# A change to a kernel

A Trainium2 kernel in raw Bass. Each change is traced through the code before it is run; then its result is given, and at the end why.

## The inputs

From the reference program:

~~~python
D_MODEL = 1024
BATCH = 1
SEQ = 512
DEPTH = 2
N_MIXERS = 2
N_NSA_LAYERS = (DEPTH + N_MIXERS - 1) // N_MIXERS
N_DIFF_LAYERS = DEPTH // N_MIXERS
REL_BUCKETS = 32
REL_MAX_DIST = 128
N_BIAS_MAPS = 16
NSA_HEADS = 16
NSA_GROUPS = 4
NSA_HPG = NSA_HEADS // NSA_GROUPS
NSA_HEAD_DIM = D_MODEL // NSA_HEADS
NSA_WIDTH = NSA_HEADS * NSA_HEAD_DIM
NSA_KV = NSA_GROUPS * NSA_HEAD_DIM
CMP_BLOCK = 32
CMP_STRIDE = 16
CMP_HIDDEN = 2 * NSA_HEAD_DIM
SEL_BLOCK = 64
SEL_TOPK = 8
WINDOW = 512
NSA_QBLOCK = 64
NSA_SPLIT_SIZES = [NSA_WIDTH] + [NSA_KV] * 6 + [3 * NSA_HEADS, NSA_WIDTH]
NSA_IN = sum(NSA_SPLIT_SIZES)
DIFF_HEADS = 8
DIFF_HALF = D_MODEL // (2 * DIFF_HEADS)
DIFF_VDIM = 2 * DIFF_HALF
DIFF_WIDTH = DIFF_HEADS * DIFF_VDIM
DIFF_IN = 4 * DIFF_WIDTH
DIFF_QBLOCK = 128
NEG = -1e30
BIG = 1e9
EPS = 1e-6
N_A_LAYERS = DEPTH // 2
N_B_LAYERS = DEPTH - N_A_LAYERS
HEAD_DIM = 64
RWKV_HEADS = D_MODEL // HEAD_DIM
DECAY_LORA = 64
AAA_LORA = 64
GATE_LORA = 160
def setup_inputs(seed=0):
    out = dict(first_inputs(seed))
    for name, value in second_inputs(seed + 1).items():
        if name != "x":
            out[name + "_2"] = value
    return out
def setup_inputs(seed=0):
    import zlib
    import numpy as np
    out = dict(_drawn_inputs(seed))
    spreads = {}
    factors = {'w_decay1_2': 8.0, 'w_decay2_2': 8.0, 'gn_b_2': 5.724, 'sinks_2': 8.0, 'conv_b_2': 5.84}
    for name, (base, spread) in spreads.items():
        noise = np.random.default_rng([zlib.crc32(name.encode()), seed]).standard_normal(out[name].shape)
        drawn = base * np.exp(spread * noise) if base else spread * noise
        out[name] = __import__('jax').numpy.asarray(drawn.astype(out[name].dtype))
    for name, factor in factors.items():
        out[name] = (out[name] * factor).astype(out[name].dtype)
    return out
~~~

## The kernel

This version passes the check below. Parts that the changes do not touch are left out, as marked.

~~~python
from contextlib import ExitStack
import numpy as np
import concourse.bass as bass
from concourse import mybir
ALU = mybir.AluOpType
ACT = mybir.ActivationFunctionType
AX = mybir.AxisListType.X
F32 = mybir.dt.float32
BF16 = mybir.dt.bfloat16
F32R = mybir.dt.float32r
P = 128
T = 512
NT = T // P
D = 1024
KD = D // P
NEG = -1e30
EPS = 1e-6
HEADS, GROUPS, HPG, DH = 16, 4, 4, 64
# ... lines 19 to 21 left out
NCP = 32
CMP_K = CMP_BLOCK * DH // P
# ... lines 24 to 31 left out
BLK = 32
# ... lines 33 to 41 left out
    for part in range(3):
# ... lines 43 to 69 left out
V_SUBLN = 176
V_CONV = 184
N_VEC = V_CONV + 2 * 176
# ... lines 73 to 78 stand in the diff
        words = 52496
        self.arena_base = -(-nc.sbuf_base // 32) * 32
        ctx.enter_context(nc.sbuf_tensor("arena", [P, words], F32))
        self.buffers = 0
        self.words = words
        self.ps = ctx.enter_context(nc.psum_tensor("ps", [P, 8, 512], F32))
        self.at = 0
        self.x = self.take(NT, D)
        self.uT_at = self.at
        self.uT = self.take(KD, T)
# ... lines 89 to 96 stand in the diff
        self.post_g = self.take(D)
        self.stat_at = self.at
        self.stat = self.take(256)
# ... lines 100 to 105 left out
        self.ident = self.const[:, C_IDENT:C_IDENT + P]
        self.proj_ready = self.sem("proj_ready")
        self.proj_taken = self.sem("proj_taken")
        self.groups = 0
        self.raw_arrived = [self.sem(f"raw_arrived{r}") for r in range(self.RAW)]
# ... lines 111 to 113 left out
        self.loads = []
        self.splits = []
        self.hi_issued = self.lo_issued = 0
        self.slots_done = 0
        self.stage_done = self.sem("stage_done")
        self.dve_step = self.sem("dve_step")
        self.act_step = self.sem("act_step")
# ... lines 121 to 126 stand in the diff
        self.next_g_arrived = self.sem("next_g_arrived")
        self.norms = self.uhis = self.repeats = 0
# ... lines 129 to 143 stand in the diff
    def take(self, *shape, at=None):
        n = int(np.prod(shape))
        if at is None:
            at = self.at
            self.at += n + -n % 8
        assert at + n <= self.words, (at + n, self.words)
        self.buffers += 1
        v = self.nc.alloc_sbuf_tensor_at(f"buffer{self.buffers}", [P, n], F32, offset=self.arena_base + 4 * at)[:]
        if len(shape) == 2:
            v = v.rearrange("p (a b) -> p a b", a=shape[0])
        if len(shape) == 3:
            v = v.rearrange("p (a b c) -> p a b c", a=shape[0], b=shape[1])
        return v
    def take_r(self, name, a, b, at=None):
        if at is None:
            at = self.at
            self.at += a * b
        assert at + a * b <= self.words, (at + a * b, self.words)
        return self.nc.alloc_sbuf_tensor_at(name, [P, a, b], F32R, offset=self.arena_base + 4 * at)[:]
# ... lines 163 to 167 left out
    def release(self, ld, sem, value):
        self.loads[ld][4] = (sem, value)
    def release_slot(self, ld):
        self.slots_done += 1
        self.release(ld, self.slot_done, self.slots_done)
    def whole(self, ld):
        k, n = self.loads[ld][1:3]
# ... lines 175 to 181 stand in the diff
        pe.wait_ge(self.hi_ready, self.loads[ld][3] + 1)
    def wait_lo(self, pe, ld):
        pe.wait_ge(self.lo_ready, self.loads[ld][3] + 1)
    def fetch(self, sp, ld):
        src, k, n, _, _ = self.loads[ld]
        if ld >= self.RAW:
            _, _, _, part, release = self.loads[ld - self.RAW]
            if part is None:
                sp.wait_ge(*release)
            else:
                sp.wait_ge(self.lo_ready, part + 1)
        sp.dma_start(self.whole(ld)[0:src.shape[0]], src).then_inc(self.raw_arrived[ld % self.RAW], 16)
    def split_hi(self, act, upto):
        while self.hi_issued < len(self.splits) and self.splits[self.hi_issued] <= upto:
            part = self.hi_issued
# ... lines 197 to 205 stand in the diff
        while self.lo_issued < len(self.splits) and self.splits[self.lo_issued] <= upto:
            part = self.lo_issued
# ... lines 208 to 215 stand in the diff
        g = self.groups
        self.groups += n
        return g
    def warm_up(self):
# ... lines 220 to 229 stand in the diff
        if g >= 4:
            pe.wait_ge(self.proj_taken, g - 3)
class Steps:
    def __init__(self, eng, sem):
        self.eng, self.sem, self.n = eng, sem, 0
    def __call__(self, ins):
        self.n += 1
        ins.then_inc(self.sem, 1)
        self.eng.wait_ge(self.sem, self.n)
def w_cols(w, c0, n):
    return w.rearrange("(k p) m -> p k m", p=P)[:, :, c0:c0 + n]
def project_features(env, pe, ld, rhs, g, cols=P, ready=None):
# ... lines 242 to 249 left out
        nc.tensor.matmul(out, hi[:, k, :], rhs[0][:, k, :], start=(k == 0), stop=False)
        nc.tensor.matmul(out, hi[:, k, :], rhs[1][:, k, :], start=False, stop=False)
    env.wait_lo(pe, ld)
# ... lines 253 to 259 stand in the diff
    width = n // banks
    def out(i, b):
        return env.ps[:, 2 * i + b, :] if banks == 2 else env.ps[:, 4 + i, 0:n]
    def highs(index, i):
        hi = env.parts(lds[index])[0]
        for k in range(m):
            for part in range(2):
                for b in range(banks):
                    nc.tensor.matmul(out(i, b), lhs[part][:, index * m + k, i * P:(i + 1) * P],
                                     hi[:, k, b * width:(b + 1) * width],
                                     start=(index + k == 0 and part == 0), stop=False)
    def lows(index, i):
        lo = env.parts(lds[index])[1]
        for k in range(m):
            for b in range(banks):
                stop = index * m + k == kd - 1
                mm = nc.tensor.matmul(out(i, b), lhs[0][:, index * m + k, i * P:(i + 1) * P],
                                      lo[:, k, b * width:(b + 1) * width], start=False, stop=stop)
                if stop:
# ... lines 279 to 288 stand in the diff
        env.wait_lo(pe, lds[index])
# ... lines 290 to 302 stand in the diff
    for k in range(0, kd, m):
        lds.append(env.load(w_cols(w, c0, n)[:, k:k + m, :]))
        if k + m < kd:
# ... lines 306 to 309 left out
def load_features(env, w, c0, n, cols=P):
    out = []
    for c in range(c0, c0 + n, cols):
        ld = env.load(w_cols(w, c, cols))
# ... lines 314 to 319 left out
        self.env = env
# ... lines 321 to 328 left out
class Setup(Stage):
    def __init__(self, env):
        super().__init__(env)
        self.bias = env.take(HEADS, T, at=env.words - HEADS * T)
# ... lines 333 to 349 left out
        env, io, nc = self.env, self.env.io, self.env.nc
# ... lines 351 to 353 left out
        for part in range(3):
# ... lines 355 to 373 left out
    def tensor(self, pe):
        env, nc = self.env, self.env.nc
# ... lines 376 to 378 left out
        for n in range(6):
            size = [128, 56, 88, 88, 88, 88][n]
            tr = nc.tensor.transpose(env.ps[:, n // 4, (n % 4) * P:(n % 4) * P + size], self.rows[0:size, n, :],
# ... lines 382 to 384 left out
        env, nc = self.env, self.env.nc
# ... lines 386 to 394 left out
        env, nc = self.env, self.env.nc
# ... lines 396 to 404 left out
        for part in range(3):
# ... lines 406 to 415 left out
        env, nc = self.env, self.env.nc
# ... lines 417 to 424 left out
class Renorm:
    def __init__(self, env, g_row, u):
        self.env, self.g_row, self.u = env, g_row, u
        self.rms_n = env.norms - NT * env.repeats
        self.n, self.hi_n, self.g_n = env.norms, env.uhis, env.norms // NT + 1
# ... lines 430 to 432 left out
        self.un = env.big.rearrange("p (t d) -> p t d", t=NT)
        self.ssq, self.rms, self.rstd = env.stat[:, 0:4], env.stat[:, 4:8], env.stat[:, 8:12]
    def fetch(self, pool):
        env = self.env
# ... lines 437 to 453 stand in the diff
        for k in range(KD):
            tr = nc.tensor.transpose(env.ps[:, 2 * i + k // 4, (k % 4) * P:(k % 4 + 1) * P],
                                     self.un[:, i, k * P:(k + 1) * P], env.ident)
        tr.then_inc(env.un_turned, 1)
    def turned(self, i):
        return self.env.ps[:, 2 * i:2 * i + 2, :].rearrange("p b (k t) -> p (b k) t", t=P)
    def high(self, act, i):
        env, nc = self.env, self.env.nc
        act.wait_ge(env.un_turned, self.n + i + 1)
        nc.scalar.activation(self.u[0][:, :, i * P:(i + 1) * P], self.turned(i),
                             ACT.Copy).then_inc(env.uhi_ready if len(self.u) == 2 else env.uT_ready, 1)
    def low(self, dve, i):
        env, nc = self.env, self.env.nc
        if len(self.u) == 2:
            dve.wait_ge(env.uhi_ready, self.hi_n + i + 1)
            nc.vector.tensor_tensor(self.u[1][:, :, i * P:(i + 1) * P], self.turned(i),
                                    self.u[0][:, :, i * P:(i + 1) * P].bitcast(F32),
                                    ALU.subtract).then_inc(env.uT_ready, 1)
    def wait(self, pe):
        pe.wait_ge(self.env.uT_ready, self.n + NT)
class Norm(Stage):
    def __init__(self, env, g_row, u, x_arrived):
        super().__init__(env)
        self.norm, self.x_arrived = Renorm(env, g_row, u), x_arrived
    def gpsimd(self, pool, step):
        self.norm.fetch(pool)
# ... lines 480 to 493 stand in the diff
        for i in range(NT):
            self.norm.turn(pe, i)
        self.norm.wait(pe)
class NormAgain(Stage):
    def __init__(self, env, norm):
        super().__init__(env)
        self.norm = norm
# ... lines 501 to 506 left out
    def tensor(self, pe):
        for i in range(NT):
            self.norm.turn(pe, i)
        self.norm.wait(pe)
class Output(Stage):
    def __init__(self, env, w_out, g_row, oT, o=None, z=None, kd=KD, following=None):
        super().__init__(env)
# ... lines 514 to 616 stand in the diff
        self.m, self.setup = m, setup
        w = env.io["nsa_w_in"][0]
        width = GROUPS * DH
        self.q = load_features(env, w, 0, D)
# ... lines 621 to 630 left out
        env, nc = self.env, self.env.nc
        u = self.m.u
        for ld, g in self.q + self.kvc:
# ... lines 634 to 636 left out
        for keys, (lds, g) in self.branches:
# ... lines 638 to 640 left out
        ld, g = self.gates
        project_tokens(env, pe, [ld], u, g)
        for ld, g in self.z:
# ... lines 644 to 655 left out
    def scalar(self, act, step):
        env, nc, m = self.env, self.env.nc, self.m
        env.split_hi(act, self.q[0][0])
        for j, (ld, g) in enumerate(self.q):
            env.split_hi(act, ld + 1)
            act.wait_ge(env.proj_ready, g + 1)
            nc.scalar.activation(m.qT[:, j, :], env.bank(g), ACT.Copy, scale=DH ** -0.5).then_inc(env.proj_taken, 1)
        for j, (ld, g) in enumerate(self.kvc):
            env.split_hi(act, ld + 1)
            dst = (m.kcT, m.vcT)[j // 2]
            act.wait_ge(env.proj_ready, g + 1)
# ... lines 667 to 672 left out
        for (keys, (lds, g)), (kT, v) in zip(self.branches, ((m.ksT, m.vs), (m.kwT, m.vw))):
# ... lines 674 to 685 left out
        ld, g = self.gates
# ... lines 687 to 691 left out
        for k, (ld, g) in enumerate(self.z):
# ... lines 693 to 696 left out
class NsaCompress(Stage):
# ... lines 698 to 716 left out
    def tensor(self, pe):
        env, nc, m = self.env, self.env.nc, self.m
        pe.wait_ge(m.small_arrived, 16 * 5)
        for kv in range(2):
            tr = nc.tensor.transpose(env.ps[:, 4, kv * CMP_K:(kv + 1) * CMP_K], m.pe_rows[0:CMP_K, kv, :],
# ... lines 722 to 724 left out
        for kv, src in enumerate((m.kcT, m.vcT)):
            for k in range(CMP_K):
# ... lines 727 to 731 left out
                bias = nc.tensor.matmul(env.ps[:, 5, 2 * kv:2 * kv + 2],
# ... lines 733 to 746 left out
    def scalar(self, act, step):
        env, nc, m = self.env, self.env.nc, self.m
        act.wait_ge(self.hid_bias_taken, 1)
        for kv in range(2):
            act.wait_ge(self.hid_ready, kv + 1)
            nc.scalar.activation(m.hid[:, kv, 0:GROUPS * NC], env.ps[:, 6 + kv, 0:GROUPS * NC], ACT.Silu,
                                 bias=m.hid_bias[:, 2 * kv:2 * kv + 1]).then_inc(self.hid_taken, 1)
    def vector(self, dve, step):
        env, nc, m = self.env, self.env.nc, self.m
# ... lines 756 to 776 left out
        env, nc, m = self.env, self.env.nc, self.m
# ... lines 778 to 817 left out
        env, nc, m = self.env, self.env.nc, self.m
# ... lines 819 to 831 left out
        env, nc, m = self.env, self.env.nc, self.m
# ... lines 833 to 835 left out
        def take(i):
            dve.wait_ge(self.bias_ready, i + 1)
            if i >= 2:
                dve.wait_ge(self.p_ready, i - 1)
            nc.vector.tensor_copy(m.sc[:, i % 2, :], env.ps[:, 6, :]).then_inc(self.bias_taken, 1)
            dve.wait_ge(self.bias_taken, i + 1)
            dve.wait_ge(self.s_ready, i + 1)
            for odd in range(2):
                part = m.sc[:, i % 2, :].rearrange("p (h two c) -> p h two c", two=2, c=NCP)[:, :, odd, :]
                add = nc.vector.tensor_tensor(part, env.ps[:, 7 - 5 * odd, 0:256].rearrange("p (h c) -> p h c", c=NCP),
                                              part, ALU.add)
            add.then_inc(self.s_taken, 1)
            dve.wait_ge(self.s_taken, i + 1)
# ... lines 849 to 886 left out
        env, nc, m = self.env, self.env.nc, self.m
# ... lines 888 to 896 left out
        def turn(u):
            i = self.units[u][0]
            pe.wait_ge(self.p_ready, u + 1)
            if u >= 3:
                self.copied(pe, u - 3)
            for kt in range(i + 1):
                tr = nc.tensor.transpose(env.ps[:, 3 + u % 3, kt * P:(kt + 1) * P], m.p[:, u % 4, kt * P:(kt + 1) * P],
                                         env.ident)
            tr.then_inc(self.pT_ready, 1)
# ... lines 906 to 931 left out
        env, nc, m = self.env, self.env.nc, self.m
# ... lines 933 to 963 left out
        env, nc, m = self.env, self.env.nc, self.m
# ... lines 965 to 1004 left out
        def take(*shape):
            nonlocal at
            v = env.take(*shape, at=at)
            at += int(np.prod(shape))
            return v
        self.bias = bias
# ... lines 1011 to 1040 left out
        self.nmax, self.psum, self.scale = small(16), small(16), small(16)
# ... lines 1042 to 1045 left out
    def __init__(self, env, at=None):
        self.env, self.at = env, env.area if at is None else at
# ... lines 1048 to 1054 left out
        take = Area(env)
        self.bias = bias
        self.qT, self.kT, self.v = take(KD, T), take(KD, T), take(NT, D)
        self.u = [env.take_r("diff_u_hi", KD, T, at=env.uT_at), env.take_r("diff_u_lo", KD, T, at=take.at)]
        self.oT = [env.take_r("diff_o_hi", KD, T, at=env.area), env.take_r("diff_o_lo", KD, T, at=env.area + KD * T)]
# ... lines 1060 to 1066 left out
        self.nmax, self.psum, self.scale, self.inv = small(6), small(6), small(6), small(8)
# ... lines 1068 to 1085 left out
        env, u = self.env, self.m.u
        for ld, g in self.qk:
            project_features(env, pe, ld, u, g)
        lds, g = self.v
        project_tokens(env, pe, lds, u, g)
        for ld, g in self.z:
            project_features(env, pe, ld, u, g)
    def scalar(self, act, step):
        env, nc, m = self.env, self.env.nc, self.m
        env.split_hi(act, self.qk[0][0])
        for j, (ld, g) in enumerate(self.qk):
# ... lines 1097 to 1100 left out
        lds, g = self.v
# ... lines 1102 to 1106 left out
        for k, (ld, g) in enumerate(self.z):
# ... lines 1108 to 1136 left out
        env, nc, m = self.env, self.env.nc, self.m
# ... lines 1138 to 1146 left out
        def turn(u):
            i = self.units[u][0]
            pe.wait_ge(self.a_ready, u + 1)
            if u >= 2:
                pe.wait_ge(self.pT_copied, u - 1)
            for kt in range(i + 1):
                tr = nc.tensor.transpose(env.ps[:, 4 + u % 2, kt * P:(kt + 1) * P],
                                         m.p[:, 2 * (u % 3), kt * P:(kt + 1) * P], env.ident)
            tr.then_inc(self.pT_ready, 1)
# ... lines 1156 to 1174 left out
        env, nc, m = self.env, self.env.nc, self.m
# ... lines 1176 to 1195 left out
        env, nc, m = self.env, self.env.nc, self.m
# ... lines 1197 to 1217 left out
        def take(b):
            dve.wait_ge(self.pv_done, 4 * b + 4)
            nc.vector.tensor_tensor(
                m.o[:, self.units[4 * b][0], 512 * (b % 2):512 * (b % 2) + 512].rearrange("p (u d) -> p u d", d=P),
                env.ps[:, 6 + b % 2, :].rearrange("p (u d) -> p u d", d=P),
                m.inv[:, 4 * (b % 2):4 * (b % 2) + 4].unsqueeze(2).to_broadcast([P, 4, P]),
                ALU.mult).then_inc(self.o_taken, 1)
# ... lines 1225 to 1249 left out
        self.ms_ready, self.rstd_ready = env.sem("subln_ms"), env.sem("subln_rstd")
# ... lines 1251 to 1255 left out
        env, nc, m = self.env, self.env.nc, self.m
# ... lines 1257 to 1266 left out
class FfnUp(Stage):
# ... lines 1268 to 1271 left out
        self.lds = []
        self.g0 = env.groups
# ... lines 1274 to 1281 left out
        env, nc = self.env, self.env.nc
        for n, ld in enumerate(self.lds):
# ... lines 1284 to 1289 left out
    def scalar(self, act, step):
        env, nc, m = self.env, self.env.nc, self.m
# ... lines 1292 to 1300 left out
        for j in range(FT):
            for half in range(2):
# ... lines 1303 to 1308 left out
                nc.scalar.activation(m.conv[:, 2 * (j % 2) + half, :], env.bank(g), ACT.Identity,
                                     scale=self.col(2, half, j), bias=self.col(3, half, j)).then_inc(self.scaled, 1)
# ... lines 1311 to 1318 left out
    def vector(self, dve, step):
        env, nc, m = self.env, self.env.nc, self.m
# ... lines 1321 to 1325 left out
        def act_lo(j):
            dve.wait_ge(self.act_hi_ready, j + 1)
            nc.vector.tensor_tensor(m.act[1][:, j, :], m.gelu[:, j % 2, :], m.act[0][:, j, :].bitcast(F32),
                                    ALU.subtract).then_inc(self.act_done, 1)
        for j in range(FT):
            for half in range(2):
# ... lines 1332 to 1336 left out
                nc.vector.scalar_tensor_tensor(c[:, 2:T], env.bank(g)[:, 0:T - 2], self.col(0, half, j), c[:, 2:T],
                                               ALU.mult, ALU.add).then_inc(env.proj_taken, 1)
# ... lines 1339 to 1351 left out
        take = Area(env, env.big_at)
# ... lines 1353 to 1355 left out
        take = Area(env)
# ... lines 1357 to 1362 left out
        self.nmax, self.psum, self.esink, self.scale = take(16), take(16), take(16), take(16)
        self.o = env.big.rearrange("p (t d) -> p t d", t=NT)
class KvProject(Stage):
    def __init__(self, env, m, g_row):
        super().__init__(env)
        self.again = Renorm(env, g_row, m.u)
# ... lines 1369 to 1373 left out
    def tensor(self, pe):
        env = self.env
        for ld, g in self.keys:
            project_features(env, pe, ld, self.m.u, g)
        project_tokens(env, pe, self.values[0], self.m.u, self.values[1], elsewhere=len(self.keys))
    def gpsimd(self, pool, step):
        self.again.fetch(pool)
# ... lines 1381 to 1387 stand in the diff
        for j, (ld, g) in enumerate(self.keys):
            env.split_hi(act, ld + 1)
            act.wait_ge(env.proj_ready, g + 1)
# ... lines 1391 to 1394 left out
            cp.then_inc(env.proj_taken, 1)
        lds, g = self.values
        env.split_hi(act, lds[-1] + 1)
        for i in range(NT):
            act.wait_ge(env.proj_ready, g + i + 1)
            nc.scalar.activation(m.v[:, i, :], env.ps[:, 4 + i, 0:256], ACT.Copy).then_inc(env.proj_taken, 1)
        env.split_hi(act, lds[-1] + 2)
class SwaProject(Stage):
# ... lines 1403 to 1411 left out
        for ld, g in self.q:
            project_features(self.env, pe, ld, self.m.u, g)
    def scalar(self, act, step):
        env, nc = self.env, self.env.nc
        env.split_hi(act, self.q[0][0])
        for j, (ld, g) in enumerate(self.q):
            env.split_hi(act, ld + 1)
            act.wait_ge(env.proj_ready, g + 1)
# ... lines 1420 to 1422 left out
            cp.then_inc(env.proj_taken, 1)
# ... lines 1424 to 1429 left out
class SwaAttend(Attend):
# ... lines 1431 to 1435 left out
    def tensor(self, pe):
        env, nc, m = self.env, self.env.nc, self.m
# ... lines 1438 to 1446 left out
        def turn(u):
            i = self.units[u][0]
            pe.wait_ge(self.p_ready, u + 1)
            if u >= 3:
                pe.wait_ge(self.pT_copied, u - 2)
            for kt in range(1 + (i > 0)):
                tr = nc.tensor.transpose(env.ps[:, 3 + u % 3, kt * P:(kt + 1) * P], m.p[:, u % 3, kt * P:(kt + 1) * P],
                                         env.ident)
            tr.then_inc(self.pT_ready, 1)
# ... lines 1456 to 1473 left out
    def scalar(self, act, step):
        env, nc, m = self.env, self.env.nc, self.m
        n_units = len(self.units)
        def exp(u):
# ... lines 1478 to 1483 left out
            nc.scalar.activation(m.p[:, u % 3, 0:n], m.s[:, u % 3, 0:n], ACT.Exp, scale=-1.0,
                                 bias=m.nmax[:, u % 16:u % 16 + 1],
                                 accum_out=m.psum[:, u % 16:u % 16 + 1]).then_inc(self.p_ready, 1)
# ... lines 1487 to 1494 left out
    def vector(self, dve, step):
        env, nc, m = self.env, self.env.nc, self.m
        n_units = len(self.units)
        band = env.const[:, C_BAND:C_BAND + 2 * P]
        def bias(u):
# ... lines 1500 to 1513 left out
        def combine(b):
            at, h0 = 8 * (b % 2), 8 * (b % 2)
            dve.wait_ge(self.s_biased, 8 * b + 8)
            nc.vector.tensor_tensor(m.esink[:, at:at + 8], m.nmax[:, at:at + 8], m.sinks[:, h0:h0 + 8],
                                    ALU.add).then_inc(self.esum_ready, 1)
# ... lines 1519 to 1533 left out
class RwkvMemory:
    def __init__(self, env):
# ... lines 1536 to 1545 stand in the diff
        self.sg = take(2, T)
        self.mixes = [[env.take_r("mix0_hi", KD, T, at=env.big_at), env.take_r("mix0_lo", KD, T, at=slot(4))],
                      [env.take_r("mix1_hi", KD, T, at=slot(2)), env.take_r("mix1_lo", KD, T, at=slot(3))]]
        self.oT = [env.take_r("rwkv_o_hi", KD, T, at=env.uT_at), env.take_r("rwkv_o_lo", KD, T, at=slot(2))]
        self.z = self.decay
        core = Area(env, env.uT_at)
        self.ring = []
        for _ in range(2):
            ring = {"ab": core(4, P), "ak": core(4, P), "rs": core(8, P), "tok": core(2, 2, P)}
# ... lines 1555 to 1557 left out
        self.S = core(KD, DH)
# ... lines 1559 to 1564 left out
        take = Area(env, env.stat_at + 64)
# ... lines 1566 to 1579 left out
class RwkvProject(Stage):
# ... lines 1581 to 1599 left out
    def vector(self, dve, step):
        env, nc, m = self.env, self.env.nc, self.m
        step(nc.vector.tensor_scalar(m.xx[:, :, 0:1], env.uT[:, :, 0:1], -1.0, None, ALU.mult))
        def low(n, k):
            dve.wait_ge(self.mix_hi_ready, KD * n + k + 1)
            nc.vector.tensor_tensor(m.mixes[n % 2][1][:, k, :], env.pair_tmp[:, k % 2, :],
                                    m.mixes[n % 2][0][:, k, :].bitcast(F32), ALU.subtract).then_inc(self.mix_ready, 1)
# ... lines 1607 to 1622 left out
        env, nc, m = self.env, self.env.nc, self.m
        for n, lds in enumerate(([self.w1], self.k, [self.a1], self.r, self.g1)):
# ... lines 1625 to 1630 left out
        for (ld, g), hid in zip(self.second, (m.tanh_w, m.hid_a)):
# ... lines 1632 to 1636 left out
    def scalar(self, act, step):
        env, nc, m = self.env, self.env.nc, self.m
        def high(n, k):
            if n >= 2 and k == 0:
                act.wait_ge(env.proj_ready, self.last[n - 2] + 1)
            act.wait_ge(self.mixed, KD * n + k + 1)
            nc.scalar.activation(m.mixes[n % 2][0][:, k, :], env.pair_tmp[:, k % 2, :],
                                 ACT.Copy).then_inc(self.mix_hi_ready, 1)
        def take(entry, dst, func, rows=P):
            ld, g = entry
            env.split_hi(act, ld + 1)
            act.wait_ge(env.proj_ready, g + 1)
            nc.scalar.activation(dst, env.bank(g)[0:rows, :], func).then_inc(env.proj_taken, 1)
# ... lines 1650 to 1670 left out
        lds, g = self.v
# ... lines 1672 to 1677 left out
        for (ld, g), dst, col in zip(self.second, (m.decay, m.a), (V_B, V_B + 8)):
            for k in range(KD):
                act.wait_ge(env.proj_ready, g + k + 1)
                nc.scalar.activation(dst[:, k, :], env.bank(g + k), ACT.Sigmoid,
                                     bias=env.vec[:, col + k:col + k + 1]).then_inc(env.proj_taken, 1)
# ... lines 1683 to 1694 left out
        env, nc, m = self.env, self.env.nc, self.m
# ... lines 1696 to 1714 left out
        env, nc, m = self.env, self.env.nc, self.m
# ... lines 1716 to 1731 left out
        env, nc, m = self.env, self.env.nc, self.m
# ... lines 1733 to 1759 left out
        env, nc, m = self.env, self.env.nc, self.m
# ... lines 1761 to 1789 left out
        env, nc, m = self.env, self.env.nc, self.m
        c = DECAY_SCALE
        step(nc.scalar.activation(m.coef, m.mid, ACT.Exp, scale=-c))
        nc.scalar.activation(m.epos, m.mid, ACT.Exp, scale=c).then_inc(self.cols_ready, 1)
# ... lines 1794 to 1801 left out
        env, nc, m = self.env, self.env.nc, self.m
# ... lines 1803 to 1817 left out
class RwkvCore(Stage):
    QUADS = [(c, pr) for c in range(NT) for pr in range(KD // 2)]
    HALF = len(QUADS) // 2
# ... lines 1821 to 1835 left out
        first = ("ab", "ak", "T", "G2", "Z")
# ... lines 1837 to 1845 left out
        engines = {"dg": None, "ab": "A", "ak": "D", "T": "A", "Z": "A", "G2": "D", "Y": "A", "OFF": "A", "Ut": "A", "V": "D",
                   "Ub": "A", "WT": "A", "SA": "D", "y": "A", "S": "D"}
        self.at, self.num, count = {}, {}, {"A": 0, "D": 0}
        for index, key in enumerate(self.order):
# ... lines 1850 to 1862 left out
        for engine, n in self.num[key].items():
# ... lines 1864 to 1873 left out
        env, nc, m = self.env, self.env.nc, self.m
        mmul = nc.tensor.matmul
        for index, (name, n) in enumerate(self.order):
# ... lines 1877 to 1970 left out
        m, ps = self.m, self.banks(("dg", n))
# ... lines 1972 to 1979 left out
        env, nc, m = self.env, self.env.nc, self.m
# ... lines 1981 to 2033 left out
        env, nc, m = self.env, self.env.nc, self.m
# ... lines 2035 to 2083 left out
        for ring in self.m.ring:
# ... lines 2085 to 2130 left out
        self.lds = [env.load(g2[0:P].unsqueeze(1), split=False), env.load(g2[P:160].unsqueeze(1), split=False)]
# ... lines 2132 to 2140 left out
        def turn(i):
            if i >= 2:
                pe.wait_ge(self.y_copied, i - 1)
            for k in range(KD):
                tr = nc.tensor.transpose(env.ps[:, 4 + 2 * (i % 2) + k // 4, (k % 4) * P:(k % 4 + 1) * P],
                                         m.kk[:, k, i * P:(i + 1) * P], env.ident)
            tr.then_inc(self.y_turned, 1)
# ... lines 2148 to 2314 left out
~~~

## The check

Each version is built for the chip and then run in the instruction-level simulator with its race detector on. The run must end, and the outputs must be finite and agree with the reference within bounds. A version can fail by a data race, a semaphore race, a deadlock, NaN or inf, wrong values, a read of memory that it has not written, or a refusal by the build. The simulator fills memory that was never written with NaN and refuses most reads of bytes that still belong to an earlier tile.

## Change 1, to the kernel above

~~~diff
--- before.py
+++ after.py
@@ -73,6 +73,7 @@
 WARM_UP = 16
 class Env:
     RAW = 3
+    PARTS = 3
     SLOT = 1024
     def __init__(self, nc, ctx, io):
         self.nc, self.ctx, self.io = nc, ctx, io
@@ -89,8 +90,8 @@
         self.big_at = self.at
         self.big = self.take(NT * D)
         self.raw = self.take(self.RAW, self.SLOT)
-        self.part_hi = self.take_r("weights_hi", 2, self.SLOT)
-        self.part_lo = self.take_r("weights_lo", 2, self.SLOT)
+        self.part_hi = self.take_r("weights_hi", self.PARTS, self.SLOT)
+        self.part_lo = self.take_r("weights_lo", self.PARTS, self.SLOT)
         self.const = self.take(N_CONST)
         self.vec = self.take(N_VEC)
         self.post_g_at = self.at
@@ -121,6 +122,7 @@
         self.pool_step = self.sem("pool_step")
         self.rms_ready = self.sem("rms_ready")
         self.un_ready = self.sem("un_ready")
+        self.rstd_ready = self.sem("rstd_ready")
         self.un_turned = self.sem("un_turned")
         self.uhi_ready = self.sem("uhi_ready")
         self.uT_ready = self.sem("uT_ready")
@@ -129,15 +131,14 @@
         self.next_g = self.pair_tmp.rearrange("p a b -> p (a b)")
         self.eps, self.sqrt_junk = self.stat[:, 12:13], self.stat[:, 13:14]
         self.tr_ready = self.sem("tr_ready")
-        self.oT_ready = self.sem("oT_ready")
+        self.oT_even_ready, self.oT_odd_ready = self.sem("oT_even_ready"), self.sem("oT_odd_ready")
         self.otmp_ready, self.oT_hi_ready = self.sem("otmp_ready"), self.sem("oT_hi_ready")
         self.yrms_ready = self.sem("yrms_ready")
         self.g_arrived = self.sem("g_arrived")
         self.outs = 0
         self.trs = 0
-        self.ots = 0
+        self.ots = self.otmps = 0
         self.stored = self.sem("stored")
-        self.x_edge_added = self.sem("x_edge_added")
         self.x_added = self.sem("x_added")
     def sem(self, name):
         return self.ctx.enter_context(self.nc.semaphore(name))
@@ -175,7 +176,7 @@
         return self.raw[:, ld % self.RAW, 0:k * n].rearrange("p (k n) -> p k n", k=k)
     def parts(self, ld):
         k, n, part = self.loads[ld][1:4]
-        return [ring[:, part % 2, 0:k * n].rearrange("p (k n) -> p k n", k=k) for ring in (self.part_hi, self.part_lo)]
+        return [ring[:, part % self.PARTS, 0:k * n].rearrange("p (k n) -> p k n", k=k) for ring in (self.part_hi, self.part_lo)]
     def wait_whole(self, eng, ld):
         eng.wait_ge(self.raw_arrived[ld % self.RAW], 16 * (ld // self.RAW + 1))
     def wait_hi(self, pe, ld):
@@ -197,9 +198,9 @@
             ld = self.splits[part]
             n = self.loads[ld][1] * self.loads[ld][2]
             self.wait_whole(act, ld)
-            if part >= 2:
-                act.wait_ge(*self.loads[self.splits[part - 2]][4])
-            self.nc.scalar.activation(self.part_hi[:, part % 2, 0:n], self.raw[:, ld % self.RAW, 0:n],
+            if part >= self.PARTS:
+                act.wait_ge(*self.loads[self.splits[part - self.PARTS]][4])
+            self.nc.scalar.activation(self.part_hi[:, part % self.PARTS, 0:n], self.raw[:, ld % self.RAW, 0:n],
                                       ACT.Copy).then_inc(self.hi_ready, 1)
             self.hi_issued += 1
     def split_lo(self, pool, upto):
@@ -208,8 +209,8 @@
             ld = self.splits[part]
             n = self.loads[ld][1] * self.loads[ld][2]
             pool.wait_ge(self.hi_ready, part + 1)
-            self.nc.gpsimd.tensor_tensor(self.part_lo[:, part % 2, 0:n], self.raw[:, ld % self.RAW, 0:n],
-                                         self.part_hi[:, part % 2, 0:n].bitcast(F32),
+            self.nc.gpsimd.tensor_tensor(self.part_lo[:, part % self.PARTS, 0:n], self.raw[:, ld % self.RAW, 0:n],
+                                         self.part_hi[:, part % self.PARTS, 0:n].bitcast(F32),
                                          ALU.subtract).then_inc(self.lo_ready, 1)
             self.lo_issued += 1
     def group(self, n=1):
@@ -220,10 +221,7 @@
         for _ in range(WARM_UP):
             self.nc.tensor.matmul(self.ps[:, 7, :], self.hot[:, 0:P], self.hot[:, 0:512], start=True, stop=True)
     def wait_x(self, eng, n, i):
-        if i in (0, NT - 1):
-            eng.wait_ge(self.x_edge_added, 2 * n + 1 + (i > 0))
-        else:
-            eng.wait_ge(self.x_added, (NT - 2) * n + i)
+        eng.wait_ge(self.x_added, NT * n + i + 1)
     def bank(self, g):
         return self.ps[:, g % 4, :]
     def wait_bank(self, pe, g):
@@ -253,7 +251,7 @@
     for k in range(KD):
         mm = nc.tensor.matmul(out, lo[:, k, :], rhs[0][:, k, :], start=False, stop=(k == KD - 1))
     mm.then_inc(env.proj_ready, 1)
-def project_tokens(env, pe, lds, lhs, g, kd=KD, elsewhere=0):
+def project_tokens(env, pe, lds, lhs, g, kd=KD, elsewhere=0, turns=None, ending=None):
     nc = env.nc
     m, n = env.loads[lds[0]][1:3]
     banks = -(-n // 512)
@@ -279,10 +277,31 @@
                     mm.then_inc(env.proj_ready, 1)
         if i == NT - 1 and index < len(lds) - 1:
             mm.then_inc(env.slot_done, 1)
+    def both(index, i):
+        env.wait_lo(pe, lds[index])
+        highs(index, i)
+        lows(index, i)
     if g > elsewhere:
         pe.wait_ge(env.proj_taken, g - elsewhere)
-    apart = len(lds) - 2 if banks == 2 else len(lds)
-    for index in range(apart):
+    first, apart = 0, len(lds) - env.PARTS if banks == 2 else len(lds)
+    if turns:
+        first = 3
+        turns.turn(pe, 0)
+        turns.turn(pe, 1)
+        k = 2
+        for index, i in ((0, 0), (0, 1), (0, 2), (1, 0), (1, 1), (1, 2), (2, 0),
+                         (0, 3), (1, 3), (2, 1), (2, 2), (2, 3)):
+            if i == 0:
+                turns.wait_turned(pe, index)
+            if (index, i) == (0, 3):
+                turns.wait_banks(pe)
+            both(index, i)
+            if k < KD:
+                turns.turn(pe, k)
+                k += 1
+    for index in range(first, apart):
+        if turns:
+            turns.wait_turned(pe, index)
         env.wait_hi(pe, lds[index])
         for i in range(NT):
             highs(index, i)
@@ -290,13 +309,13 @@
         for i in range(NT):
             lows(index, i)
     if apart < len(lds):
-        a, b = apart, apart + 1
-        env.wait_lo(pe, lds[a])
-        for index, i in ((a, 0), (a, 1), (a, 2), (b, 0), (a, 3), (b, 1), (b, 2), (b, 3)):
-            if (index, i) == (b, 0):
-                env.wait_lo(pe, lds[b])
-            highs(index, i)
-            lows(index, i)
+        a, b, c = range(apart, len(lds))
+        if turns:
+            turns.wait_turned(pe, c)
+        for index, i in ((a, 0), (b, 0), (a, 1), (c, 0), (b, 1), (c, 1), (a, 2), (b, 2), (c, 2), (a, 3), (b, 3), (c, 3)):
+            both(index, i)
+            if ending and (index, i) == (b, 3):
+                ending()
 def load_tokens(env, w, c0, n, kd=KD):
     m = env.SLOT // n
     lds = []
@@ -437,17 +456,26 @@
         pool.dma_start(env.next_g, self.g_row.partition_broadcast(P)).then_inc(env.next_g_arrived, 16)
     def square(self, act, step, i):
         env, nc = self.env, self.env.nc
-        step(nc.scalar.activation(self.un[:, i, :], env.x[:, i, :], ACT.Square, accum_out=self.ssq[:, i:i + 1]))
+        step(nc.scalar.activation(env.uT[:, :, i * P:(i + 1) * P], env.x[:, i, :].rearrange("p (k t) -> p k t", t=P),
+                                  ACT.Square, accum_out=self.ssq[:, i:i + 1]))
         nc.scalar.activation(self.rms[:, i:i + 1], self.ssq[:, i:i + 1], ACT.Sqrt, scale=1.0 / D,
                              bias=env.eps).then_inc(env.rms_ready, 1)
-    def scale(self, dve, step, i, again=False):
+    def scale(self, dve, i):
         env, nc = self.env, self.env.nc
-        if not again:
-            dve.wait_ge(env.rms_ready, self.rms_n + i + 1)
-            step(nc.vector.reciprocal(self.rstd[:, i:i + 1], self.rms[:, i:i + 1]))
         dve.wait_ge(env.next_g_arrived, 16 * self.g_n)
         nc.vector.scalar_tensor_tensor(self.un[:, i, :], env.x[:, i, :], self.rstd[:, i:i + 1], env.next_g,
                                        ALU.mult, ALU.mult).then_inc(env.un_ready, 1)
+    def gain(self, dve, i):
+        env, nc = self.env, self.env.nc
+        dve.wait_ge(env.next_g_arrived, 16 * self.g_n)
+        nc.vector.tensor_tensor(self.un[:, i, :], env.x[:, i, :], env.next_g, ALU.mult)
+    def invert(self, dve, i):
+        dve.wait_ge(self.env.rms_ready, self.rms_n + i + 1)
+        self.env.nc.vector.reciprocal(self.rstd[:, i:i + 1], self.rms[:, i:i + 1]).then_inc(self.env.rstd_ready, 1)
+    def unit(self, act, i):
+        act.wait_ge(self.env.rstd_ready, self.rms_n + i + 1)
+        self.env.nc.scalar.activation(self.un[:, i, :], self.un[:, i, :], ACT.Copy,
+                                      scale=self.rstd[:, i:i + 1]).then_inc(self.env.un_ready, 1)
     def turn(self, pe, i):
         env, nc = self.env, self.env.nc
         pe.wait_ge(env.un_ready, self.n + i + 1)
@@ -480,14 +508,18 @@
         self.env.split_lo(pool, 1)
     def scalar(self, act, step):
         act.wait_ge(self.x_arrived, 16)
+        self.norm.square(act, step, 0)
         for i in range(NT):
-            self.norm.square(act, step, i)
+            if i + 1 < NT:
+                self.norm.square(act, step, i + 1)
+            self.norm.unit(act, i)
         self.env.split_hi(act, 1)
         for i in range(NT):
             self.norm.high(act, i)
     def vector(self, dve, step):
         for i in range(NT):
-            self.norm.scale(dve, step, i)
+            self.norm.gain(dve, i)
+            self.norm.invert(dve, i)
         for i in range(NT):
             self.norm.low(dve, i)
     def tensor(self, pe):
@@ -514,103 +546,148 @@
         self.o, self.oT, self.kd, self.g_row, self.z = o, oT, kd, g_row, z
         self.n = env.outs
         env.outs += 1
-        self.ot0, self.tr0 = env.ots, env.trs
+        self.ot0, self.tmp0 = env.ots, env.otmps
         if o is not None:
             env.ots += KD
-            env.trs += KD
+        if z is not None:
+            env.otmps += KD
         self.lds, self.g0 = load_tokens(env, w_out, 0, D, kd)
         self.y = env.big.rearrange("p (t d) -> p t d", t=NT)
         self.ssq, self.rms, self.rstd = env.stat[:, 16:20], env.stat[:, 20:24], env.stat[:, 24:28]
         self.tmp = env.pair_tmp
         self.norm = Renorm(env, *following) if following else None
+    def wait_turned(self, eng, k):
+        eng.wait_ge((self.env.oT_even_ready, self.env.oT_odd_ready)[k % 2], self.ot0 // 2 + k // 2 + 1)
+    def wait_banks(self, pe):
+        if self.z is not None:
+            pe.wait_ge(self.env.otmp_ready, self.tmp0 + KD)
+        else:
+            self.wait_turned(pe, KD - 2)
+            self.wait_turned(pe, KD - 1)
+    def turn(self, pe, k):
+        env, nc = self.env, self.env.nc
+        if k >= 2:
+            if self.z is not None:
+                pe.wait_ge(env.otmp_ready, self.tmp0 + k - 1)
+            else:
+                self.wait_turned(pe, k - 2)
+        for t in range(NT):
+            tr = nc.tensor.transpose(env.ps[:, 6 + k % 2, t * P:(t + 1) * P],
+                                     self.o[:, t, k * P:(k + 1) * P], env.ident)
+        tr.then_inc(env.tr_ready, 1)
+    def turned(self, k):
+        return self.tmp[:, k % 2, :] if self.z is not None else self.env.ps[:, 6 + k % 2, :]
     def tensor(self, pe):
-        env, nc = self.env, self.env.nc
-        if self.o is not None:
-            for k in range(KD):
-                if k >= 2:
-                    pe.wait_ge(env.otmp_ready, self.ot0 + k - 1)
-                for t in range(NT):
-                    tr = nc.tensor.transpose(env.ps[:, 6 + k % 2, t * P:(t + 1) * P],
-                                             self.o[:, t, k * P:(k + 1) * P], env.ident)
-                tr.then_inc(env.tr_ready, 1)
-            pe.wait_ge(env.oT_ready, self.ot0 + KD)
-        project_tokens(env, pe, self.lds, self.oT, self.g0, self.kd)
+        env = self.env
+        turns = self if self.o is not None else None
+        ending = (lambda: self.norm.turn(pe, 0)) if self.norm else None
+        project_tokens(env, pe, self.lds, self.oT, self.g0, self.kd, turns=turns, ending=ending)
         if self.norm:
-            for i in range(NT):
+            for i in range(1, NT):
                 self.norm.turn(pe, i)
             self.norm.wait(pe)
     def scalar(self, act, step):
         env, nc = self.env, self.env.nc
         env.split_hi(act, self.lds[0])
         for k in range(KD if self.o is not None else 0):
-            act.wait_ge(env.otmp_ready, self.ot0 + k + 1)
-            nc.scalar.activation(self.oT[0][:, k, :], self.tmp[:, k % 2, :], ACT.Copy).then_inc(env.oT_hi_ready, 1)
+            if self.z is not None:
+                act.wait_ge(env.otmp_ready, self.tmp0 + k + 1)
+            else:
+                act.wait_ge(env.tr_ready, self.ot0 + k + 1)
+            nc.scalar.activation(self.oT[0][:, k, :], self.turned(k), ACT.Copy).then_inc(env.oT_hi_ready, 1)
+            if k in (1, 3):
+                env.split_hi(act, self.lds[(k + 1) // 2])
         env.split_hi(act, self.lds[-1])
         nc.scalar.activation(env.sqrt_junk, env.eps, ACT.Sqrt)
-        for i in range(NT + 3):
-            if i < NT:
-                act.wait_ge(env.proj_ready, self.g0 + 2 * i + 2)
-                step(nc.scalar.activation(self.y[:, i, :].rearrange("p (b n) -> p b n", b=2),
-                                          env.ps[:, 2 * i:2 * i + 2, :], ACT.Square,
-                                          accum_out=self.ssq[:, i:i + 1]))
-                nc.scalar.activation(self.rms[:, i:i + 1], self.ssq[:, i:i + 1], ACT.Sqrt, scale=1.0 / D,
-                                     bias=env.eps).then_inc(env.yrms_ready, 1)
-            if self.norm and 1 <= i <= NT:
-                env.wait_x(act, self.n, i - 1)
-                self.norm.square(act, step, i - 1)
-            if self.norm and i >= 3:
-                self.norm.high(act, i - 3)
-                env.split_hi(act, self.lds[-1] + min(i - 2, 2))
+        def square(i):
+            act.wait_ge(env.proj_ready, self.g0 + 2 * i + 2)
+            step(nc.scalar.activation(self.y[:, i, :].rearrange("p (b n) -> p b n", b=2),
+                                      env.ps[:, 2 * i:2 * i + 2, :], ACT.Square,
+                                      accum_out=self.ssq[:, i:i + 1]))
+            nc.scalar.activation(self.rms[:, i:i + 1], self.ssq[:, i:i + 1], ACT.Sqrt, scale=1.0 / D,
+                                 bias=env.eps).then_inc(env.yrms_ready, 1)
+        def square_x(i):
+            env.wait_x(act, self.n, i)
+            self.norm.square(act, step, i)
+        square(0)
+        square(1)
+        if self.norm:
+            square_x(0)
+            self.norm.unit(act, 0)
+        square(2)
+        if self.norm:
+            square_x(1)
+            self.norm.high(act, 0)
+            self.norm.unit(act, 1)
+        square(3)
+        if self.norm:
+            square_x(2)
+            self.norm.high(act, 1)
+            self.norm.unit(act, 2)
+            square_x(3)
+            env.split_hi(act, self.lds[-1] + 1)
+            self.norm.high(act, 2)
+            self.norm.unit(act, 3)
+            env.split_hi(act, self.lds[-1] + 2)
+            self.norm.high(act, 3)
     def gpsimd(self, pool, step):
         env = self.env
         pool.dma_start(env.post_g, self.g_row.partition_broadcast(P)).then_inc(env.g_arrived, 16)
+        if self.o is not None and self.z is not None:
+            env.split_lo(pool, self.lds[0])
+            for k in range(1, KD, 2):
+                pool.wait_ge(env.oT_hi_ready, self.ot0 + k + 1)
+                env.nc.gpsimd.tensor_tensor(self.oT[1][:, k, :], self.tmp[:, k % 2, :], self.oT[0][:, k, :].bitcast(F32),
+                                            ALU.subtract).then_inc(env.oT_odd_ready, 1)
+                if k <= 3:
+                    env.split_lo(pool, self.lds[(k + 1) // 2])
         if self.norm:
             env.split_lo(pool, self.lds[0])
             if self.o is not None:
-                pool.wait_ge(env.oT_ready, self.ot0 + KD)
+                self.wait_turned(pool, KD - 2)
             self.norm.fetch(pool)
-        env.split_lo(pool, self.lds[-1])
-        for i in range(1, NT - 1):
-            pool.wait_ge(env.proj_taken, self.g0 + 2 * i + 2)
-            env.nc.gpsimd.tensor_tensor(env.x[:, i, :], env.x[:, i, :], self.y[:, i, :],
-                                        ALU.add).then_inc(env.x_added, 1)
-        env.split_lo(pool, self.lds[-1] + 2)
+        env.split_lo(pool, self.lds[-1] + 2 if self.norm else self.lds[-1])
     def vector(self, dve, step):
         env, nc = self.env, self.env.nc
         for k in range(KD if self.o is not None else 0):
-            tr, tmp = env.ps[:, 6 + k % 2, :], self.tmp[:, k % 2, :]
-            dve.wait_ge(env.tr_ready, self.tr0 + k + 1)
-            if k >= 2:
-                dve.wait_ge(env.oT_ready, self.ot0 + k - 1)
+            tr = env.ps[:, 6 + k % 2, :]
             if self.z is not None:
-                nc.vector.tensor_tensor(tmp, tr, self.z[:, k, :], ALU.mult).then_inc(env.otmp_ready, 1)
+                dve.wait_ge(env.tr_ready, self.ot0 + k + 1)
+                if k >= 2:
+                    self.wait_turned(dve, k - 2)
+                nc.vector.tensor_tensor(self.tmp[:, k % 2, :], tr, self.z[:, k, :], ALU.mult).then_inc(env.otmp_ready, 1)
+                if k % 2:
+                    self.low(dve, k - 1)
             else:
-                nc.vector.tensor_copy(tmp, tr).then_inc(env.otmp_ready, 1)
-            if k:
-                self.low(dve, k - 1)
-        if self.o is not None:
-            self.low(dve, KD - 1)
+                self.low(dve, k)
         dve.wait_ge(env.g_arrived, 16 * (self.n + 1))
-        for i in range(NT + 3):
-            if i < NT:
-                dve.wait_ge(env.yrms_ready, NT * self.n + i + 1)
-                step(nc.vector.reciprocal(self.rstd[:, i:i + 1], self.rms[:, i:i + 1]))
-                y = self.y[:, i, :]
-                nc.vector.scalar_tensor_tensor(y, env.ps[:, 2 * i:2 * i + 2, :].rearrange("p b n -> p (b n)"),
-                                               self.rstd[:, i:i + 1], env.post_g, ALU.mult,
-                                               ALU.mult).then_inc(env.proj_taken, 2)
-            if i in (0, NT - 1):
-                dve.wait_ge(env.proj_taken, self.g0 + 2 * i + 2)
-                nc.vector.tensor_tensor(env.x[:, i, :], env.x[:, i, :], y, ALU.add).then_inc(env.x_edge_added, 1)
-            if self.norm and 1 <= i <= NT:
-                self.norm.scale(dve, step, i - 1)
-            if self.norm and i >= 3:
-                self.norm.low(dve, i - 3)
+        def add(i):
+            dve.wait_ge(env.yrms_ready, NT * self.n + i + 1)
+            step(nc.vector.reciprocal(self.rstd[:, i:i + 1], self.rms[:, i:i + 1]))
+            step(nc.vector.scalar_tensor_tensor(self.y[:, i, :], env.ps[:, 2 * i:2 * i + 2, :].rearrange("p b n -> p (b n)"),
+                                                self.rstd[:, i:i + 1], env.post_g, ALU.mult, ALU.mult))
+            nc.vector.tensor_tensor(env.x[:, i, :], env.x[:, i, :], self.y[:, i, :], ALU.add).then_inc(env.x_added, 1)
+        add(0)
+        if self.norm:
+            dve.wait_ge(env.x_added, NT * self.n + 1)
+            self.norm.gain(dve, 0)
+        for i in range(1, NT):
+            add(i)
+            if self.norm:
+                self.norm.invert(dve, i - 1)
+                dve.wait_ge(env.x_added, NT * self.n + i + 1)
+                self.norm.gain(dve, i)
+                if i >= 2:
+                    self.norm.low(dve, i - 2)
+        if self.norm:
+            self.norm.invert(dve, NT - 1)
+            self.norm.low(dve, NT - 2)
+            self.norm.low(dve, NT - 1)
     def low(self, dve, k):
         env = self.env
         dve.wait_ge(env.oT_hi_ready, self.ot0 + k + 1)
-        env.nc.vector.tensor_tensor(self.oT[1][:, k, :], self.tmp[:, k % 2, :], self.oT[0][:, k, :].bitcast(F32),
-                                    ALU.subtract).then_inc(env.oT_ready, 1)
+        env.nc.vector.tensor_tensor(self.oT[1][:, k, :], self.turned(k), self.oT[0][:, k, :].bitcast(F32),
+                                    ALU.subtract).then_inc((env.oT_even_ready, env.oT_odd_ready)[k % 2], 1)
 class NsaProject(Stage):
     def __init__(self, env, m, setup):
         super().__init__(env)
@@ -1381,7 +1458,7 @@
         self.env.split_lo(pool, self.values[0][-1] + 2)
     def vector(self, dve, step):
         for i in range(NT):
-            self.again.scale(dve, step, i, again=True)
+            self.again.scale(dve, i)
     def scalar(self, act, step):
         env, nc, m = self.env, self.env.nc, self.m
         env.split_hi(act, self.keys[0][0])
@@ -1536,10 +1613,10 @@
         slot = lambda n: env.area + n * KD * T
         take = Area(env)
         self.r, self.k, self.a = take(KD, T), take(KD, T), take(KD, T)
-        both = take(2, 2 * KD * T)
-        self.rhs = both[:, :, 0:KD * T].rearrange("p a (k t) -> p a k t", k=KD)
+        both = take(3, KD * T)
+        self.rhs = both[:, 0:3:2, :].rearrange("p a (k t) -> p a k t", k=KD)
         self.decay, self.kk = self.rhs[:, 0], self.rhs[:, 1]
-        self.v = both[:, 0, KD * T:2 * KD * T].rearrange("p (t d) -> p t d", t=NT)
+        self.v = both[:, 1, :].rearrange("p (t d) -> p t d", t=NT)
         take.at = slot(6)
         self.xx = self.kk
         self.tanh_w, self.hid_a = take(T), take(T)
~~~

### Trace

1. The hunks in order.
- `PARTS = 3`: `part_hi` and `part_lo` go from 2 to 3 slots of 1024 words. `parts`, `split_hi` and `split_lo` index by it.
- New semaphores are `rstd_ready`, `oT_even_ready`, `oT_odd_ready`; `x_edge_added` goes, and `otmps` is a new counter.
- `wait_x` uses only `x_added`, at `NT * n + i + 1`.
- `project_tokens` gains `turns` and `ending`, and its tail takes three slots.
- `Renorm`: `square` writes its junk to `env.uT`; `gain`, `invert` and `unit` split the old `scale`.
- `Norm` uses these.
- `Output` is rewritten: transposes through banks 6 and 7 between projections, odd low parts on GpSimd when `z` exists, residual adds all on VectorE.
- `KvProject.vector` drops two arguments.
- `RwkvMemory` packs `both` into 3 blocks of 4096 words, formerly 4.

2. Space. The weight rings grow by 2 × 1024 words = 8 KiB per partition, and the RWKV block gives back 4096 words. `N_CONST` and several memories are in lines left out, so no total can be formed. In RWKV, `both[:, 0:3:2, :]` picks blocks 0 and 2 and `v` is block 1. These are disjoint, and 3 + 3 blocks end at `slot(6)`, which agrees with `take.at = slot(6)`.

3. Ring of three. Part 3 reuses slot 0 and waits for the release of part 0. In `Output` with kd = 8, `m = 1024 // 1024 = 1` gives 8 loads and `apart = 5`. With turns, indices 0, 1, 2 are interleaved, then 3 and 4 run whole, then a, b, c = 5, 6, 7. `slot_done` rises at (0,3), (1,3), (2,3), 3, 4, (5,3), (6,3), which is the order of the releases. For kd = 22, `apart` is 19 and the order is again by index.

4. Norm. Does `unit(0)` read `un` before `gain(0)` has written it? `gain` has no increment, but `invert` follows it on VectorE and carries `.then_inc(self.env.rstd_ready, 1)`. VectorE is a strict FIFO queue, and the Trainium skill (VectorE: DVE Perf Modes) says the next op does not start until the pipe empties, while warning that this is no visibility fence for a same-engine read. Here the reader is ScalarE, behind a semaphore raised by a later op, and `unit` waits for `rms_n + i + 1`. `square` reads x and writes `uT`, not `un`, so the write-write conflict with `gain` is gone.

5. Turns, with `z`. PE runs turn 0, turn 1, then (0,0). That needs the low part of k = 0, which VectorE does after its k = 1 product; `tr_ready` reaches 2 before this, so it proceeds. Turn 2 waits `otmp_ready >= tmp0 + 1`. (1,0) needs GpSimd's k = 1 and `split_lo(lds[1])`; ScalarE splits `lds[1]` after k = 1, so that closes. (2,0) comes after turn 7; GpSimd splits `lds[2]` after k = 3, which depends on turn 3, issued after (0,1). No cycle.
Banks 6 and 7 are also token tile 3's output: `turns.wait_banks(pe)` before (0,3) asks for all 8 products, which read those banks. The tmp slot of k is rewritten only after `wait_turned(dve, k - 2)`, whose increment follows the high read.

6. Tail. PE order is (a,0), (b,0), (a,1), (c,0), (b,1), (c,1), (a,2), (b,2), (c,2), (a,3), (b,3), `ending`, (c,3). `ending` turns tile 0 into banks 0 and 1 and waits for `un_ready`. ScalarE reaches `unit(0)` after `square(0)`, `square(1)` and `square_x(0)`; these need tokens 0 and 1 of c, already issued. `unit(0)` needs `invert(0)`, placed after `add(1)`, which needs only `square(1)`. No cycle, and `add(0)` has read banks 0 and 1 by then.

7. Do `square_x(0)` and `high(0)` overwrite `rwkv_o_hi`, at `uT_at`, while (c,3) reads it? The matmul takes `lhs[part][:, index * m + k, i * P:(i + 1) * P]`, columns 384 to 511 for i = 3; the writes hit columns 0 to 127. They are disjoint. Placement of the FFN's operands is left out.

8. `y` and `un` share `big`. `gain(i)` overwrites y[i] only after `dve.wait_ge(env.x_added, ...)`, so the add has read it.

9. Removed waits and increments in `Output.vector`. The old scaling instruction carried `ALU.mult).then_inc(env.proj_taken, 2)`, four times, so 8 per `Output`. The new one is `step(nc.vector.scalar_tensor_tensor(...))`, and `Steps.__call__` raises only the step semaphore, with `ins.then_inc(self.sem, 1)`. The next instruction raises `x_added`. Is `proj_taken` raised elsewhere in the new `Output`? `scalar` raises `yrms_ready`, `rms_ready` and norm semaphores; `gpsimd` lost its `proj_taken` wait and raises none; `tensor` raises `proj_ready` through `project_tokens`. Nothing raises `proj_taken`.

10. Does the group counter still count those 8? `load_tokens`'s last lines are left out and untouched. `square` still waits `self.g0 + 2 * i + 2` on `proj_ready`, and PE raises that 8 times per `Output`. The old code waited `proj_taken` at `g0 + 2 * i + 2` too. So both counters ran with `groups`, 8 per `Output`.

11. Run it. Let the first `Output` start at G. PE's wait `proj_taken >= G` passes. Afterwards `groups` is G + 8 and `proj_taken` stays at G. The next stage's first feature group is g = G + 8, and `wait_bank` asks `pe.wait_ge(self.proj_taken, g - 3)` = G + 5. The consumer that would raise the count waits for that group's `proj_ready`, which PE has not produced. The call of `wait_bank` is in left-out lines, but the printed test in `project_tokens`, `if g > elsewhere: pe.wait_ge(env.proj_taken, g - elsewhere)`, settles it: the FFN's own `Output` has elsewhere = 0 and asks for every earlier group, of which the 8 of each earlier `Output` are never counted. PE blocks for ever there at the latest.

12. Remaining places. `again.scale(dve, i)` still raises `un_ready` and reads `rstd` kept from before. `x_added` rises 4 per `Output`, matching `NT * n + i + 1`.

13. Weighing. The lost `proj_taken` increments stop PE in the stage after the first `Output` on every schedule. The column-sharing between the early norm and the last token tile is closed by disjoint columns where printed. Space stays open but has no evidence against it. The forecast is a hang: PE waiting on `proj_taken`, every other engine waiting on PE.

Verdict before the run: it deadlocks (chance of passing: 4 in 100).

### Result

The version failed with a data race.

~~~text
RaceCondition: Single-core race (core 0)
WRITE(buffer10_60) without proper synchronization with prior op READ(buffer10_60) which is Pool instruction #83, but this WRITE is only synchronized with Pool instructions through #82. The current op is SDMA packets on SWDGE queue 0 (qPoolDynamic) engines 0,1,2,3,4,5,6,7,8,9,10,11,12,13,14,15 (#7 on engine 0).
Prior Instruction I-20891 :  PL TensorTensor wait:S[oT_hi_ready]>=8 out=[dt.float32r@nsa_u_lo_72_set+3584:[[4096, 128], [1, 512]]] in=[dt.float32@buffer10_60_set+512:[[1024, 128], [1, 512]], dt.float32@nsa_u_hi_71_set+3584:[[4096, 128], [1, 512]]] op=AluOpType.subtract  update:S[oT_odd_ready]++1
Current Instruction I-20893 :  PL DMACopy wait:S[oT_even_ready]>=4 out=[dt.float32@buffer10_60_set:[[1024, 128], [1, 1024]]] in=[dt.float32@in_norm_pre_set+1024:[[0, 128], [1, 1024]]] queue=qPoolDynamic mode=Copy oob_is_err=True cce_op=AluOpType.bypass single_packet=False ant_dge_precooked=False  update:S[next_g_arrived]+=16
~~~

## Trying a fix

The prior operation, Pool #83, is the GpSimd subtraction for k = 7: it reads `self.tmp[:, k % 2, :]`, the second half of `buffer10_60`. The DMA of `next_g`, laid over the same buffer, waits only for `oT_even_ready` >= 4. Change 1 replaced the `oT_ready` wait by `wait_turned(pool, KD - 2)`, while k = 7 raises `oT_odd_ready`; queue order does not finish that read. The repair must wait for both parities. Without `z`, the same block has a likely deadlock: Pool has split only `lds[0]`, but turn 6 follows (1,0), which needs `lds[1]`, unless an earlier stage split it. Pool must split up to `lds[2]` first. Separately, steps 9 to 11 hold: `proj_taken` lost 8 increments per `Output`; they return on the scaling instruction, the last reader of those banks.

~~~diff
--- before.py
+++ after.py
@@ -645,5 +645,7 @@
             env.split_lo(pool, self.lds[0])
             if self.o is not None:
+                env.split_lo(pool, self.lds[2])
                 self.wait_turned(pool, KD - 2)
+                self.wait_turned(pool, KD - 1)
             self.norm.fetch(pool)
         env.split_lo(pool, self.lds[-1] + 2 if self.norm else self.lds[-1])
@@ -665,6 +667,8 @@
             dve.wait_ge(env.yrms_ready, NT * self.n + i + 1)
             step(nc.vector.reciprocal(self.rstd[:, i:i + 1], self.rms[:, i:i + 1]))
-            step(nc.vector.scalar_tensor_tensor(self.y[:, i, :], env.ps[:, 2 * i:2 * i + 2, :].rearrange("p b n -> p (b n)"),
-                                                self.rstd[:, i:i + 1], env.post_g, ALU.mult, ALU.mult))
+            nc.vector.scalar_tensor_tensor(self.y[:, i, :], env.ps[:, 2 * i:2 * i + 2, :].rearrange("p b n -> p (b n)"),
+                                           self.rstd[:, i:i + 1], env.post_g, ALU.mult,
+                                           ALU.mult).then_inc(env.proj_taken, 2)
+            dve.wait_ge(env.proj_taken, self.g0 + 2 * i + 2)
             nc.vector.tensor_tensor(env.x[:, i, :], env.x[:, i, :], self.y[:, i, :], ALU.add).then_inc(env.x_added, 1)
         add(0)
~~~

`oT_odd_ready` >= 4 covers the k = 7 read before the DMA starts, and its producers do not need the fetch. The early splits need only turns up to 3, so they add no cycle. Four increments of 2 restore the 8 groups, and the wait at `g0 + 2 * i + 2` orders the add after the scaling as before. The remaining risk is a race or a blocked stage behind left-out lines, since the first run stopped in the first `Output`. Chance of passing: 77 in 100.

The patched version passed the check.

The run confirms that the patched version passes the check; it was not run on a chip. The wait for the odd half cures the race. `proj_taken` had no run of its own, so it is not proven alone. The early split rests on a guess about left-out lines: it matters only without `z`, and only where no earlier stage has split these parts. The try's sentence "Pool must split up to `lds[2]` first" asks for more than the printed order needs: turn 6 follows (1,1) and turn 7 follows (1,2), both before (2,0), so the two waits need only `lds[1]`. Without `z` the low parts of this `Output` read PSUM instead of `tmp`, so the added odd wait guards none of its reads there. The printed code shows no further place to mend.

## Why change 1 failed

The rule that decides the case is the race detector's: a Pool DMA that stands in the queue behind a Pool read is not thereby ordered after it, and the message counts this one only through Pool #82. The earlier kernel did every low part on VectorE, and Pool waited for all of them with `oT_ready` at `self.ot0 + KD`.

The trace in hindsight. Step 5 went wrong. It says "The tmp slot of k is rewritten only after `wait_turned(dve, k - 2)`", which counts only VectorE as a writer. Step 1 did not record that `next_g` aliases `pair_tmp`, and no step visited the fetch in `Output.gpsimd`, although the diff shows both its weakened wait and the odd subtractions moving onto Pool. Step 5 also traced the turns only with `z`, so the order of Pool's splits and waits without `z` went unchecked.

Step 2 also errs, without bearing on the result: the unchanged `take.at = slot(6)` already reused the first 2048 words of the fourth block of `both`, so the RWKV block gives back 2048 words, not 4096, and the placement of `decay`, `v` and `kk` is the same as before.

Steps 9 to 11 hold as a reading of the code: the count is left 8 short per `Output`, likely a hang had the run gone on; not run. The patched version restores the increments and a wait on them. Step 13's ranking was wrong: the hang needs a stage after the first `Output`, whereas the race, with `ot0` = 0, lies inside that `Output`.

To carry over. When part of a buffer's reads moves to the engine that also issues a DMA over the same bytes, list every alias of the buffer and check that semaphores or an explicit drain order the DMA after the completion of the reads on each engine, directly or through a chain of waits. Standing behind a read in the queue is not enough.
